# Decode path of the SSM stage: how the state-readout rows are turned into columns, and where the vector engine reads them

A Trainium2 kernel in raw Bass, reviewed for correctness before it was run.

## The reference

~~~python
import jax, jax.numpy as jnp
from jax import lax
import numpy as np
D_MODEL = 1024
BATCH = 1
SEQ = 256
DEPTH = 2
DEC_BATCH = 8
DEC_SEQ = 1
PAST_LEN = 1024
PAGE_SIZE = 128
N_A_LAYERS = DEPTH // 2
N_B_LAYERS = DEPTH - N_A_LAYERS
D_PLE = 256
D_FF = 2816
EPS = 1e-6
SSM_EXPAND = 2
D_INNER = SSM_EXPAND * D_MODEL
SSM_HEAD_DIM = 64
SSM_HEADS = D_INNER // SSM_HEAD_DIM
SSM_GROUPS = 8
HEADS_PER_GROUP = SSM_HEADS // SSM_GROUPS
D_STATE = 128
CONV_W = 4
CONV_DIM = D_INNER + 2 * SSM_GROUPS * D_STATE
SSD_CHUNK = 128
ATT_HEAD_DIM = 64
ATT_HEADS = D_MODEL // ATT_HEAD_DIM
ATT_KV_HEADS = 4
ATT_GROUP = ATT_HEADS // ATT_KV_HEADS
WINDOW = 128
Q_BLOCK = 128
ROPE_THETA = 10000.0
kernel_name = "yoco_mamba2_swa_sink_macaron_decoder_step"
F32 = jnp.float32
def rmsnorm(x, g):
    xf = x.astype(F32)
    y = xf * lax.rsqrt(jnp.mean(xf * xf, axis=-1, keepdims=True) + EPS)
    return (y * g.astype(F32)).astype(x.dtype)
def swiglu(x, wi, wo):
    gt, up = jnp.split(x @ wi, 2, axis=-1)
    return (jax.nn.silu(gt) * up) @ wo
def rope(x, pos):
    half = x.shape[-1] // 2
    inv = ROPE_THETA ** (-jnp.arange(half, dtype=F32) / half)
    ang = pos.astype(F32)[:, None] * inv[None, :]
    cos = jnp.cos(ang)[None, :, None, :]
    sin = jnp.sin(ang)[None, :, None, :]
    xf = x.astype(F32)
    x1, x2 = xf[..., :half], xf[..., half:]
    return jnp.concatenate([x1 * cos - x2 * sin, x2 * cos + x1 * sin], axis=-1).astype(x.dtype)
def ssd_scan(x, dt, a, bm, cm, h0):
    bsz, t_len = x.shape[:2]
    L = min(SSD_CHUNK, t_len)
    t_pad = -(-t_len // L) * L
    pad = t_pad - t_len
    if pad:
        def pw(arr):
            return jnp.pad(arr, [(0, 0), (0, pad)] + [(0, 0)] * (arr.ndim - 2))
        x, dt, bm, cm = pw(x), pw(dt), pw(bm), pw(cm)
    nc = t_pad // L
    G, E, P, N = SSM_GROUPS, HEADS_PER_GROUP, SSM_HEAD_DIM, D_STATE
    xf = x.astype(F32).reshape(bsz, nc, L, G, E, P)
    dtc = dt.astype(F32).reshape(bsz, nc, L, G, E)
    bc = bm.astype(F32).reshape(bsz, nc, L, G, N)
    cc = cm.astype(F32).reshape(bsz, nc, L, G, N)
    xdt = xf * dtc[..., None]
    cum = jnp.cumsum(dtc * a.reshape(G, E), axis=2)
    cum_t = jnp.moveaxis(cum, 2, -1)
    causal = jnp.tril(jnp.ones((L, L), dtype=bool))
    seg = cum_t[..., :, None] - cum_t[..., None, :]
    decay = jnp.exp(jnp.where(causal, seg, -jnp.inf))
    cb = jnp.einsum('bclgn,bcsgn->bcgls', cc, bc)
    y_intra = jnp.einsum('bcgels,bcsgep->bclgep', cb[:, :, :, None] * decay, xdt)
    cum_last = cum[:, :, -1]
    to_end = jnp.exp(cum_last[:, :, None] - cum)
    s_chunk = jnp.einsum('bclgn,bclgep->bcgepn', bc, xdt * to_end[..., None])
    def step(h, inp):
        s_c, dec_c = inp
        return h * dec_c[..., None, None] + s_c, h
    h_init = h0.astype(F32).reshape(bsz, G, E, P, N)
    h_last, h_in = lax.scan(step, h_init, (jnp.moveaxis(s_chunk, 1, 0), jnp.moveaxis(jnp.exp(cum_last), 1, 0)))
    h_in = jnp.moveaxis(h_in, 0, 1)
    y_inter = jnp.einsum('bclgn,bcgepn->bclgep', cc, h_in) * jnp.exp(cum)[..., None]
    y = (y_intra + y_inter).reshape(bsz, t_pad, SSM_HEADS, P)[:, :t_len]
    return y, h_last.reshape(bsz, SSM_HEADS, P, N)
def mamba2_mixer(u, w_in, conv_w, conv_b, dt_bias, a_log, d_skip, norm_g, w_out, ssm0, conv0):
    bsz, t_len, _ = u.shape
    z, xbc, dt_raw = jnp.split(u @ w_in, [D_INNER, D_INNER + CONV_DIM], axis=-1)
    xbc_full = jnp.concatenate([conv0.astype(xbc.dtype), xbc], axis=1)
    conv = conv_b + sum(xbc_full[:, k:k + t_len] * conv_w[k] for k in range(CONV_W))
    xbc_act = jax.nn.silu(conv)
    xs, bm, cm = jnp.split(xbc_act, [D_INNER, D_INNER + SSM_GROUPS * D_STATE], axis=-1)
    xs = xs.reshape(bsz, t_len, SSM_HEADS, SSM_HEAD_DIM)
    bm = bm.reshape(bsz, t_len, SSM_GROUPS, D_STATE)
    cm = cm.reshape(bsz, t_len, SSM_GROUPS, D_STATE)
    dt = jax.nn.softplus(dt_raw.astype(F32) + dt_bias.astype(F32))
    a = -jnp.exp(a_log.astype(F32))
    y, h_last = ssd_scan(xs, dt, a, bm, cm, ssm0)
    y = y + d_skip.astype(F32)[:, None] * xs.astype(F32)
    gated = y.reshape(bsz, t_len, D_INNER) * jax.nn.silu(z.astype(F32))
    gg = gated.reshape(bsz, t_len, SSM_GROUPS, D_INNER // SSM_GROUPS)
    gg = gg * lax.rsqrt(jnp.mean(gg * gg, axis=-1, keepdims=True) + EPS)
    out = (gg.reshape(bsz, t_len, D_INNER) * norm_g.astype(F32)).astype(u.dtype) @ w_out
    return out, h_last.astype(ssm0.dtype), xbc_full[:, -(CONV_W - 1):].astype(conv0.dtype)
def shared_kv(x, kv_norm, w_kv, k_norm, pos):
    bsz, t_len, _ = x.shape
    k, v = jnp.split(rmsnorm(x, kv_norm) @ w_kv, 2, axis=-1)
    k = k.reshape(bsz, t_len, ATT_KV_HEADS, ATT_HEAD_DIM)
    v = v.reshape(bsz, t_len, ATT_KV_HEADS, ATT_HEAD_DIM)
    return rope(rmsnorm(k, k_norm), pos), v
def window_attention(q, k_all, v_all, hist_valid, sinks):
    bsz, t_len = q.shape[:2]
    qb = Q_BLOCK if t_len % Q_BLOCK == 0 else t_len
    nb = t_len // qb
    kspan = qb + WINDOW
    starts = jnp.arange(nb) * qb
    kidx = starts[:, None] + jnp.arange(kspan)[None, :]
    tq = starts[:, None] + jnp.arange(qb)[None, :]
    kb = jnp.take(k_all, kidx, axis=1)
    vb = jnp.take(v_all, kidx, axis=1)
    qg = q.reshape(bsz, nb, qb, ATT_KV_HEADS, ATT_GROUP, ATT_HEAD_DIM)
    s = jnp.einsum('bnqkgd,bnskd->bnkgqs', qg, kb).astype(F32) * (ATT_HEAD_DIM ** -0.5)
    rel = (WINDOW + tq)[:, :, None] - kidx[:, None, :]
    mask = (rel >= 0) & (rel <= WINDOW)
    if not hist_valid:
        mask = mask & (kidx[:, None, :] >= WINDOW)
    s = jnp.where(mask[None, :, None, None], s, -jnp.inf)
    sink = jnp.broadcast_to(sinks.astype(F32).reshape(ATT_KV_HEADS, ATT_GROUP)[None, None, :, :, None, None], s.shape[:-1] + (1,))
    prob = jax.nn.softmax(jnp.concatenate([s, sink], axis=-1), axis=-1)[..., :-1]
    o = jnp.einsum('bnkgqs,bnskd->bnqkgd', prob.astype(vb.dtype), vb)
    return o.reshape(bsz, t_len, ATT_HEADS * ATT_HEAD_DIM)
def trunk(x, p, ssm0, conv0, k_hist, v_hist, pos0, hist_valid, w):
    bsz, t_len, _ = x.shape
    pos = pos0 + jnp.arange(t_len)
    new_ssm, new_conv = [], []
    k_all = v_all = None
    for i in range(DEPTH):
        x = x + 0.5 * swiglu(rmsnorm(x, w['ffn1_norm'][i]), w['ffn1_wi'][i], w['ffn1_wo'][i])
        h = rmsnorm(x, w['mix_norm'][i])
        if i < N_A_LAYERS:
            out, h_last, c_last = mamba2_mixer(h, w['ssm_in'][i], w['ssm_conv_w'][i], w['ssm_conv_b'][i], w['ssm_dt_bias'][i], w['ssm_a_log'][i], w['ssm_d'][i], w['ssm_norm'][i], w['ssm_out'][i], ssm0[i], conv0[i])
            new_ssm.append(h_last)
            new_conv.append(c_last)
        else:
            j = i - N_A_LAYERS
            q = (h @ w['w_q'][j]).reshape(bsz, t_len, ATT_HEADS, ATT_HEAD_DIM)
            q = rope(rmsnorm(q, w['q_norm'][j]), pos)
            out = window_attention(q, k_all, v_all, hist_valid, w['attn_sinks'][j]) @ w['w_o'][j]
        x = x + out
        x = x + 0.5 * swiglu(rmsnorm(x, w['ffn2_norm'][i]), w['ffn2_wi'][i], w['ffn2_wo'][i])
        gate = jax.nn.sigmoid(rmsnorm(x, w['ple_norm'][i]) @ w['ple_gate'][i])
        x = x + gate * (p[i] @ w['ple_proj'][i])
        if i == N_A_LAYERS - 1:
            k_new, v_new = shared_kv(x, w['kv_norm'], w['w_kv'], w['k_norm'], pos)
            k_all = jnp.concatenate([k_hist.astype(k_new.dtype), k_new], axis=1)
            v_all = jnp.concatenate([v_hist.astype(v_new.dtype), v_new], axis=1)
    return x, jnp.stack(new_ssm), jnp.stack(new_conv), k_all[:, -WINDOW:], v_all[:, -WINDOW:]
def setup_inputs(seed: int = 0) -> dict:
    key = jax.random.key(seed)
    ks = list(jax.random.split(key, 48))
    cnt = [0]
    def nk():
        cnt[0] += 1
        return ks[cnt[0] - 1]
    def nrm(shape, scale):
        return scale * jax.random.normal(nk(), shape, F32)
    def gain(shape):
        return 1.0 + nrm(shape, 0.02)
    dt0 = jnp.exp(jax.random.uniform(nk(), (N_A_LAYERS, SSM_HEADS), F32, np.log(1e-3), np.log(1e-1)))
    d = {
        'x_prompt': nrm((BATCH, SEQ, D_MODEL), 1.0),
        'x_sample': nrm((DEC_BATCH, DEC_SEQ, D_MODEL), 1.0),
        'state_ssm': nrm((N_A_LAYERS, DEC_BATCH, SSM_HEADS, SSM_HEAD_DIM, D_STATE), 0.5),
        'state_conv': nrm((N_A_LAYERS, DEC_BATCH, CONV_W - 1, CONV_DIM), 1.0),
        'cache_k': nrm((DEC_BATCH, WINDOW, ATT_KV_HEADS, ATT_HEAD_DIM), 1.0),
        'cache_v': nrm((DEC_BATCH, WINDOW, ATT_KV_HEADS, ATT_HEAD_DIM), 1.0),
        'p_prompt': nrm((DEPTH, BATCH, SEQ, D_PLE), 1.0),
        'p_sample': nrm((DEPTH, DEC_BATCH, DEC_SEQ, D_PLE), 1.0),
        'ffn1_norm': gain((DEPTH, D_MODEL)),
        'ffn1_wi': nrm((DEPTH, D_MODEL, 2 * D_FF), D_MODEL ** -0.5),
        'ffn1_wo': nrm((DEPTH, D_FF, D_MODEL), D_FF ** -0.5),
        'mix_norm': gain((DEPTH, D_MODEL)),
        'ffn2_norm': gain((DEPTH, D_MODEL)),
        'ffn2_wi': nrm((DEPTH, D_MODEL, 2 * D_FF), D_MODEL ** -0.5),
        'ffn2_wo': nrm((DEPTH, D_FF, D_MODEL), D_FF ** -0.5),
        'ple_norm': gain((DEPTH, D_MODEL)),
        'ple_gate': nrm((DEPTH, D_MODEL, D_MODEL), D_MODEL ** -0.5),
        'ple_proj': nrm((DEPTH, D_PLE, D_MODEL), D_PLE ** -0.5),
        'ssm_in': nrm((N_A_LAYERS, D_MODEL, D_INNER + CONV_DIM + SSM_HEADS), D_MODEL ** -0.5),
        'ssm_conv_w': nrm((N_A_LAYERS, CONV_W, CONV_DIM), CONV_W ** -0.5),
        'ssm_conv_b': nrm((N_A_LAYERS, CONV_DIM), 0.01),
        'ssm_dt_bias': dt0 + jnp.log(-jnp.expm1(-dt0)),
        'ssm_a_log': jnp.log(jax.random.uniform(nk(), (N_A_LAYERS, SSM_HEADS), F32, 1.0, 16.0)),
        'ssm_d': gain((N_A_LAYERS, SSM_HEADS)),
        'ssm_norm': gain((N_A_LAYERS, D_INNER)),
        'ssm_out': nrm((N_A_LAYERS, D_INNER, D_MODEL), D_INNER ** -0.5),
        'kv_norm': gain((D_MODEL,)),
        'w_kv': nrm((D_MODEL, 2 * ATT_KV_HEADS * ATT_HEAD_DIM), D_MODEL ** -0.5),
        'k_norm': gain((ATT_HEAD_DIM,)),
        'w_q': nrm((N_B_LAYERS, D_MODEL, ATT_HEADS * ATT_HEAD_DIM), D_MODEL ** -0.5),
        'q_norm': gain((N_B_LAYERS, ATT_HEAD_DIM)),
        'attn_sinks': nrm((N_B_LAYERS, ATT_HEADS), 1.0),
        'w_o': nrm((N_B_LAYERS, ATT_HEADS * ATT_HEAD_DIM, D_MODEL), (ATT_HEADS * ATT_HEAD_DIM) ** -0.5),
    }
    return d
def reference(x_prompt, x_sample, state_ssm, state_conv, cache_k, cache_v, p_prompt, p_sample,
              ffn1_norm, ffn1_wi, ffn1_wo, mix_norm, ffn2_norm, ffn2_wi, ffn2_wo,
              ple_norm, ple_gate, ple_proj,
              ssm_in, ssm_conv_w, ssm_conv_b, ssm_dt_bias, ssm_a_log, ssm_d, ssm_norm, ssm_out,
              kv_norm, w_kv, k_norm, w_q, q_norm, attn_sinks, w_o):
    w = {'ffn1_norm': ffn1_norm, 'ffn1_wi': ffn1_wi, 'ffn1_wo': ffn1_wo, 'mix_norm': mix_norm,
         'ffn2_norm': ffn2_norm, 'ffn2_wi': ffn2_wi, 'ffn2_wo': ffn2_wo,
         'ple_norm': ple_norm, 'ple_gate': ple_gate, 'ple_proj': ple_proj,
         'ssm_in': ssm_in, 'ssm_conv_w': ssm_conv_w, 'ssm_conv_b': ssm_conv_b, 'ssm_dt_bias': ssm_dt_bias,
         'ssm_a_log': ssm_a_log, 'ssm_d': ssm_d, 'ssm_norm': ssm_norm, 'ssm_out': ssm_out,
         'kv_norm': kv_norm, 'w_kv': w_kv, 'k_norm': k_norm, 'w_q': w_q, 'q_norm': q_norm,
         'attn_sinks': attn_sinks, 'w_o': w_o}
    bp = x_prompt.shape[0]
    ssm0_p = jnp.zeros((N_A_LAYERS, bp, SSM_HEADS, SSM_HEAD_DIM, D_STATE), x_prompt.dtype)
    conv0_p = jnp.zeros((N_A_LAYERS, bp, CONV_W - 1, CONV_DIM), x_prompt.dtype)
    kv0_p = jnp.zeros((bp, WINDOW, ATT_KV_HEADS, ATT_HEAD_DIM), x_prompt.dtype)
    y_prompt, ssm_p, conv_p, k_p, v_p = trunk(x_prompt, p_prompt, ssm0_p, conv0_p, kv0_p, kv0_p, 0, False, w)
    y_sample, ssm_s, conv_s, k_s, v_s = trunk(x_sample, p_sample, state_ssm, state_conv, cache_k, cache_v, PAST_LEN, True, w)
    return (y_prompt, y_sample, ssm_p, conv_p, k_p, v_p, ssm_s, conv_s, k_s, v_s)
_drawn_inputs = setup_inputs
def setup_inputs(seed=0):
    import zlib
    import numpy as np
    out = dict(_drawn_inputs(seed))
    spreads = {}
    factors = {'ffn1_norm': 4.184,
     'ffn2_norm': 7.418,
     'ple_norm': 200.0,
     'ssm_conv_b': 3.54,
     'ssm_d': 32.261,
     'ssm_norm': 4.169,
     'kv_norm': 7.723,
     'k_norm': 7.262,
     'q_norm': 34.507,
     'attn_sinks': 200.0}
    for name, (base, spread) in spreads.items():
        noise = np.random.default_rng([zlib.crc32(name.encode()), seed]).standard_normal(out[name].shape)
        drawn = base * np.exp(spread * noise) if base else spread * noise
        out[name] = __import__('jax').numpy.asarray(drawn.astype(out[name].dtype))
    for name, factor in factors.items():
        out[name] = (out[name] * factor).astype(out[name].dtype)
    return out
~~~

## The kernel before

This version passed the check below.

Parts that the change does not touch are left out, as marked.

~~~python
from contextlib import ExitStack
import numpy as np
import concourse.bass as bass
from concourse import mybir
F32 = mybir.dt.float32
F32R = mybir.dt.float32r
ACT = mybir.ActivationFunctionType
ALU = mybir.AluOpType
AX = mybir.AxisListType
P = 128
D = 1024
KT = D // P
T = 256
SEQS = 8
N = T + SEQS
FT = 2816 // P
EPS = 1e-6
HEADS = 32
XT = 16
G = 8
CT = 32
WINDOW = 128
AH = 16
RING = 4
UNIT = KT * P
HALF = UNIT // 2
WARM = 30
PAD = 16
LOW = FT * N + PAD
SCALE = 64 ** -0.5
STAGES = [("f1i0", 2 * FT), ("f1o0", FT), ("sin", 49), ("sout", XT), ("f2i0", 2 * FT), ("pp0", 2), ("f2o0", FT), ("pg0", 8),
          ("f1i1", 2 * FT), ("kv", 4), ("f1o1", FT), ("q", 8), ("pp1", 2), ("o", 8), ("f2i1", 2 * FT), ("f2o1", FT), ("pg1", 8)]
NU = sum(n for _, n in STAGES)
# ... lines 34 to 42 left out
BSTAGE = {"f1o0": 0, "sout": 1, "f2o0": 2, "f1o1": 3, "o": 4, "f2o1": 5}
NORM = {"f1i0": 0, "sin": 1, "f2i0": 2, "pg0": 3, "f1i1": 4, "q": 5, "f2i1": 6, "pg1": 7}
POOLED = ["sin", "f2i0", "pg0", "f1i1", "q", "f2i1", "pg1"]
XREADY = {"f1i0": 0, "sin": 8, "f2i0": 16, "pg0": 24, "f1i1": 32, "q": 40, "f2i1": 48, "pg1": 56}
HREADY = {"f1o0": 0, "sout": FT, "f2o0": FT + XT, "f1o1": 2 * FT + XT, "o": 3 * FT + XT, "f2o1": 3 * FT + XT + 8}
C_ID, C_TRI, C_ONE, C_BLK, C_ROT, C_COS, C_SIN, C_MASK = 0, 128, 256, 384, 512, 640, 640 + N, 640 + 2 * N
C_IND, C_SEL = C_MASK + 384, C_MASK + 388
C_EPS = C_SEL + G
C_WIN = C_EPS + 1
C_EPQ = C_WIN + 38
C_SGN = C_EPQ + 1
NC_ = C_SGN + 1
G_F1, G_MIX, G_F2, G_PLE, G_KV = 0, 16, 32, 48, 64
V_CW, V_CB, V_D, V_NG, V_ALOG, V_DTB, V_KN, V_QN, V_SINKD, V_SINK = 72, 200, 232, 248, 264, 265, 266, 267, 268, 269
V_QS = 269 + AH
NV = V_QS + 1
DT_STEPS = 10
ATANH = (0.14006083166778943, 0.14000885871391391, 0.20010764547514603, 0.33333208128558084)
Z_FIRST = [0, 1, 2]
Z_AFTER = {0: [3, 4], 1: [5], 2: [6], 3: [7], 4: [8], 5: [9], 6: [10], 7: [11, 12, 13, 14, 15]}
SIN = [("dt", 0)] + [("z", _t) for _t in Z_FIRST]
for _g in range(G):
    SIN += [("conv", 4 * _g + _k) for _k in range(4)] + [("z", _t) for _t in Z_AFTER[_g]]
CONV_TILE = [t_ for _g in range(G) for t_ in (16 + _g, 24 + _g, 2 * _g, 2 * _g + 1)]
LAST_CONV = [SIN.index(("conv", 4 * _g + 3)) for _g in range(G)]
PRE_AT = 7
CHUNK_AT = [14, 17, 21, 25, 30, 35, 41, 46]
DEC_CONV_AT = [e_ + 1 for e_ in LAST_CONV]
DEC_SILU_AT = [e_ + 2 for e_ in LAST_CONV]
DEC_PROD_AT = [14] + [e_ + 3 for e_ in LAST_CONV[1:]]
DEC_AT = [16, 19, 23, 27, 32, 37, 43, 46]
GATE_AT = [19, 22, 26, 30, 36, 46, 48, 50]
NORM_AT = [t_ + 1 for t_ in GATE_AT]
SUMS_AT = [t_ + (g_ in (1, 3, 4)) for g_, t_ in enumerate(NORM_AT)]
ROOT_AT = [SUMS_AT[3], NORM_AT[7]]
APPLY_AT = 43
SLOTS = ROOT_AT[1] + 1
SPREAD_AT = [7, 8]
# ... lines 81 to 93 left out
PAIRS = 8
Q_ROUNDS = [U0["q"] // RING, (U0["q"] + 6 + PAIRS) // RING + 1]
QUERY_BANK = [0, 1, 3, 1, 0, 1, 0, 1]
EMBED_BANK = [0, 1, 2, 1, 2, 1, 6, 5]
FIRST_EMBED_BANK = [4, 5, 6, 7] + [(A0["pp0"] + _m) % 4 for _m in range(4)]
POOL_SQUARES = 3
# ... lines 100 to 103 left out
def trunk_kernel(nc, weights, xT, g1, pT, cst, vec, convst, ssm0, kcT, vc_in, ck, cv,
                 y_out, ssm_p, conv_t, kv_p, ssm_s, conv_h, k_old, v_old, kv_new):
    dtx_rows = nc.dram_tensor("dtx_rows", (G, SEQS * 256), F32, kind="Internal").ap()
    stat_rows = nc.dram_tensor("stat_rows", (G, N), F32, kind="Internal").ap()
    with ExitStack() as ctx:
        def sb(name, shape, dt=F32):
            return ctx.enter_context(nc.sbuf_tensor(name, shape, dt))
        def sem(name):
            return ctx.enter_context(nc.semaphore(name))
# ... lines 113 to 119 left out
        with nc.sbuf_tensor("under", [P, 2 * FT * N + PAD], F32) as under:
# ... lines 121 to 124 left out
            isc = under[:, LOW + 18 * N:LOW + 18 * N + 256]
            crow = under[:, LOW + 18 * N + 256:LOW + 18 * N + 512]
            c_pad = [under[:, LOW + 18 * N + 512 + 258 * b:LOW + 18 * N + 770 + 258 * b] for b in range(2)]
            late_b5 = under[:, LOW + 14 * N:LOW + 14 * N + 2048]
# ... lines 129 to 136 left out
        with nc.sbuf_tensor("xh2", [P, KT, N], F32R) as xh2, nc.sbuf_tensor("xl2", [P, KT, N], F32R) as xl2:
# ... lines 138 to 148 left out
        bank = [ctx.enter_context(nc.psum_tensor(f"bank{b}", [P, 512], F32)) for b in range(4)]
        scores_ = ctx.enter_context(nc.psum_tensor("bank45", [P, 2, 512], F32))
        bank += [scores_[:, 0, :], scores_[:, 1, :]]
        turned = ctx.enter_context(nc.psum_tensor("bank67", [P, 2, 512], F32))
        bank += [turned[:, 0, :], turned[:, 1, :]]
        ident, tri, ones = cs[:, C_ID:C_ID + P], cs[:, C_TRI:C_TRI + P], cs[:, C_ONE:C_ONE + P]
        eps = cs[:, C_EPS:C_EPS + 1]
        blk, rot = cs[:, C_BLK:C_BLK + P], cs[:, C_ROT:C_ROT + P]
# ... lines 157 to 210 left out
        dec_sel = sem("dec_sel")
        dec_read = sem("dec_read")
        dec_y = sem("dec_y")
        dtx_tr = sem("dtx_tr")
# ... lines 215 to 299 left out
        da_bc = sb("da_bc", [P, SEQS, HEADS])
        da_d = sb("da_d", [P, XT, SEQS])
        dt_d = sb("dt_d", [P, XT, SEQS])
        dtx_d = sb("dtx_d", [P, G, SEQS, 2])
# ... lines 304 to 328 left out
        w1 = [guf[:, 576 + 16 * b:592 + 16 * b].rearrange("p (k s) -> p k s", k=2) for b in range(2)]
        w2 = [guf[:, 608 + 16 * b:624 + 16 * b].rearrange("p (k s) -> p k s", k=2) for b in range(2)]
        hwork = guf[:, 512:768].rearrange("p (k s) -> p k s", k=CT)
        st = guf[:, 768:768 + N]
# ... lines 333 to 402 left out
        def _(pe):
# ... lines 404 to 512 left out
            def key_turn():
# ... lines 514 to 517 left out
                for c in range(2):
                    for n_ in range(2):
                        mm = pe.transpose(bank[5][:, 256 * c + 128 * n_:256 * c + 128 * n_ + 128], vf[:, n_, 128 * c:128 * c + 128], ident)
                mm.then_inc(v_tr, 1)
            def turn(t):
# ... lines 523 to 558 left out
            def transposes(t):
# ... lines 560 to 564 left out
                for b in range(2):
                    for n_ in range(3):
                        mm = pe.transpose(bank[6 + b][:, 128 * n_:128 * n_ + 128], probs[t % 2][:, b, 128 * n_:128 * n_ + 128], ident)
                mm.then_inc(p_tr, 1)
            def weighted_sum(t):
# ... lines 570 to 584 left out
            def decode_scores():
# ... lines 586 to 588 left out
                for q in range(SEQS):
                    for kp in range(2):
                        c_ = 512 * kp + 64 * q
                        pe.matmul(bank[0][64 * kp:64 * kp + 64, 0:128], spread_q[:, c_:c_ + 64], kc[:, kp, q, :], start=q == 0, stop=q == SEQS - 1)
                pe.wait_ge(dec_d, 1)
                pe.matmul(bank[0][:, 128:129], prod, ones[:, 0:1], start=True, stop=True).then_inc(dec_p, 1)
            def decode_turn():
                pe.wait_ge(dec_d, 2)
                pe.transpose(bank[0][:, 256:384], dP[:, 0:128], ident)
                pe.matmul(bank[0][:, 384:512], ones, dgP, start=True, stop=True).then_inc(dec_p, 1)
            def decode_values(kp):
                pe.wait_ge(dec_d, 3)
                for q in range(SEQS):
                    for b in range(2):
                        c_ = 32 * kp + 4 * q
                        r_ = 64 * kp + 32 * b + 4 * q
                        mm = pe.matmul(bank[0][64 * b:64 * b + 64, c_:c_ + 4], vc[:, q, 64 * (2 * kp + b):64 * (2 * kp + b) + 64],
                                       pTd[:, r_:r_ + 4], start=True, stop=True)
                if kp == 1:
# ... lines 608 to 675 left out
                        if j == 0:
                            if m == 1:
                                pe.wait_ge(dtx_row, 1)
                            pe.wait_ge(a_free, A0[stage] + 1)
                        else:
                            pe.wait_ge(a_free, A0[stage] + m + 1)
                        for k in range(2):
                            mm = split_products(bank[FIRST_EMBED_BANK[4 * j + m]][:, 0:N], s, 2 * m + k, ph[:, k, :], pl[:, k, :], k == 0, k == 1)
                        mm.then_inc(unit_used if m == 3 else pj_done, 1)
            def embed_piece(n):
                j, m = n // 4, n % 4
                pe.wait_ge(pl_ready, 2)
                pe.wait_ge(lo_ready, U0["pp1"] + j + 1)
                if n < 2:
                    pe.wait_ge(a_free, A0["q"] + 7 + n + 4)
                elif n == 2:
                    pe.wait_ge(m_ready, PAIRS)
                elif n < 6:
                    pe.wait_ge(a_free, A0["pp1"] + n - 2 + 1 + 4)
                elif n == 6:
                    pe.wait_ge(p_read, PAIRS - 1)
                else:
                    pe.wait_ge(s_exp, PAIRS)
                for k in range(2):
                    mm = split_products(bank[EMBED_BANK[n]][:, 0:N], (U0["pp1"] + j) % RING, 2 * m + k, ph[:, k, :], pl[:, k, :], k == 0, k == 1)
                mm.then_inc(unit_used if m == 3 else pj_done, 1)
            def chunk_in(k):
                g, c = k // 2, k % 2
                r = slice(128 * c, 128 * c + 128)
                if c == 0:
                    pe.wait_ge(conv_act, 4 * g + 4)
                if k > 0:
                    pe.wait_ge(ssd_read, k)
                    pe.wait_ge(ssd_cb, k)
                pe.matmul(bank[4][:, 0:128], xact[:, 16 + g, r], xact[:, 24 + g, r], start=True, stop=True)
                pe.transpose(bank[4][:, 128:256], xact[:, 16 + g, r], ident)
                pe.transpose(bank[4][:, 256:384], xact[:, 2 * g, r], ident)
                pe.transpose(bank[4][:, 384:512], xact[:, 2 * g + 1, r], ident).then_inc(ssd_in, 1)
                pe.wait_ge(ssd_sel, k + 1)
                diff = bank[5][:, 0:512]
                if k == 0:
                    pe.wait_ge(pre_const, 1)
                    pe.matmul(diff, ident_r, mask_r.unsqueeze(1).to_broadcast([P, 4, P]), start=True, stop=False, skip_group_check=True)
                else:
                    pe.wait_ge(mask_set, k)
                pe.matmul(diff, diffLg[k % 2], diffR[c], start=False, stop=True, skip_group_check=True).then_inc(ssd_diff, 1)
            def chunk_out(k):
                g, c = k // 2, k % 2
                yb = bank[6]
                pe.wait_ge(ssd_mm, k + 1)
                if k == 0:
                    pe.wait_ge(pre_a, 3)
                if g >= 1 and c == 0:
                    pe.wait_ge(ssd_y, g)
                for h in range(4):
                    pe.matmul(yb[64 * (h % 2):64 * (h % 2) + 64, 256 * (h // 2) + 128 * c:256 * (h // 2) + 128 * c + 128],
                              xdt[k % 2][:, 64 * h:64 * h + 64], Dm[k % 2][:, 128 * h:128 * h + 128],
                              start=h < 2, stop=c == 0, skip_group_check=True)
                if k > 0:
                    pe.wait_ge(ssd_carry, k)
                mm = pe.matmul(bank[3][:, 0:256], cbb[k % 2][:, 128:256], xte[k % 2], start=True, stop=True)
                if c == 1:
                    mm = pe.matmul(bank[3][:, 256:512], xact[:, 24 + g, 128:256], h1, start=True, stop=True)
                mm.then_inc(ssd_part, 1)
            def add_inter(g):
                pe.wait_ge(ssd_isc, g + 1)
                for n_ in range(2):
                    mm = pe.matmul(bank[6][:, 256 * n_ + 128:256 * n_ + 256], isc[:, 128 * n_:128 * n_ + 128], ident,
                                   start=False, stop=True, skip_group_check=True)
                mm.then_inc(ssd_tr, 1)
            def decode_rows(g):
                pe.wait_ge(h0_landed[H0_BUF[g]], 16 * h0_turn(g))
                pe.wait_ge(dec_act, g + 1)
                if g > 0:
                    pe.wait_ge(dec_copied, g)
                else:
                    pe.wait_ge(pre_a, 3)
                for q in range(SEQS):
                    mm = pe.matmul(bank[7][32 * (q % 4):32 * (q % 4) + 32, 0:256], c_pad[g % 2][:, 32 * q:32 * q + 32],
                                   h0buf[H0_BUF[g]][:, 256 * q:256 * q + 256], start=q < 4, stop=q >= 4)
                mm.then_inc(h0_used, 1)
            def decode_columns(g):
                pe.wait_ge(dec_copied, g + 1)
                pe.wait_ge(dec_prod, g + 1)
                if g > 0:
                    pe.wait_ge(dec_read, g)
                if DEC_AT[g] + 1 > NORM_AT[3]:
                    pe.wait_ge(gated_std, 1)
                c_ = N + 24 * g
                for t in range(2):
                    pe.matmul(bank[2][:, c_ + 8 * t:c_ + 8 * t + 8], crow[:, 128 * t:128 * t + 128],
                              ident.rearrange("p (j w) -> p w j", w=32)[:, 0:2, :], start=True, stop=True)
                pe.matmul(bank[2][:, c_ + 16:c_ + 24], ones, bc_d[:, g, :], start=True, stop=True).then_inc(dec_sel, 1)
            def norm_sums(g):
                if g < G - 1:
                    pe.wait_ge(gated_pair, g + 1)
                else:
                    pe.wait_ge(gated_sq, G)
                pe.wait_ge(dec_read, [d_ + 1 < SUMS_AT[g] for d_ in DEC_AT].count(True))
                if g >= 4:
                    pe.wait_ge(gated_std, 1)
                rows = bank[2][32 * (g % 4):32 * (g % 4) + 32, 0:N]
                tiles = 1 if g < G - 1 else 2
                for k in range(tiles):
                    mm = pe.matmul(rows, ones[:, 0:32], gsq[:, k, :], start=k == 0, stop=k == tiles - 1)
                mm.then_inc(gated_sum, 1)
            def sin_unit(j):
                u, _, s = unit(U0["sin"], 0, j)
                out = bank[sin_bank(j)]
                pe.wait_ge(lo_ready, u + 1)
                if j < 7:
                    pe.wait_ge(b_free, sin_bank(j) + 1)
                else:
                    pe.wait_ge(a_free, A0["sin"] + (j - 2 if j < 9 else j + 3))
                for k in range(KT):
                    mm = split_products(out[:, 0:N], s, k, xh[:, k, :], xl[:, k, :], k == 0, k == KT - 1)
                mm.then_inc(unit_used, 1)
            def pre_tokens():
                pe.wait_ge(dt_a_step, 6)
                pe.transpose(bank[4][:, 0:64], dd[:, 0:128], ident[0:64, 0:64])
                pe.transpose(bank[4][:, 64:128], dd[:, 128:256], ident[0:64, 0:64]).then_inc(pre_p, 1)
            def pre_sums():
                pe.wait_ge(pre_d, 1)
                for c in range(2):
                    dta = da4[c][:, 0:HEADS]
                    pe.matmul(bank[5][:, 64 * c:64 * c + 32], tri, dta, start=True, stop=True)
                    pe.matmul(bank[5][:, 64 * c + 32:64 * c + 64], ones, dta, start=True, stop=True)
                    mm = pe.matmul(bank[2][:, 128 * c:128 * c + 128], da4[c], tri, start=True, stop=True)
                mm.then_inc(pre_p, 1)
                pe.wait_ge(pre_d, 2)
                pe.matmul(bank[7][:, 0:256], ones[32:64, :], dgl[32:64], start=True, stop=True)
                pe.matmul(bank[6][:, 0:256], ones[0:32, :], dgl[0:32], start=True, stop=True).then_inc(pre_p, 1)
            def dtx_rows_out():
                pe.wait_ge(b_free, 8 * 1 + 6)
                pe.wait_ge(dec_prod, G)
                pe.transpose(bank[5][:, 0:P], dtx_d[:, :, :, :].rearrange("p g s t -> p (g s t)"), ident).then_inc(dtx_tr, 1)
            warm_up()
            ffn_in("f1i0", None)
            stage_b("f1o0", FT, "sin")
            for s_ in range(len(SIN)):
                if s_ == 1:
                    unit_pair("sin", 0)
                elif s_ > 1:
                    sin_unit(s_)
                if s_ == PRE_AT:
                    pre_tokens()
                if s_ == PRE_AT + 3:
                    pre_sums()
                for g in range(G):
                    if s_ == CHUNK_AT[g] + 3:
                        add_inter(g)
                if s_ in DEC_AT:
                    decode_rows(DEC_AT.index(s_))
                for g in range(G):
                    if s_ == CHUNK_AT[g]:
                        chunk_in(2 * g)
                    if s_ == CHUNK_AT[g] + 1:
                        chunk_in(2 * g + 1)
                        chunk_out(2 * g)
                    if s_ == CHUNK_AT[g] + 2:
                        chunk_out(2 * g + 1)
                if s_ in SUMS_AT:
                    norm_sums(SUMS_AT.index(s_))
                if s_ - 1 in DEC_AT:
                    decode_columns(DEC_AT.index(s_ - 1))
            pe.wait_ge(ssd_read, 2 * G)
            pe.wait_ge(ssd_exp, 2 * G)
            sout_part(0, (4, 5, 7))
            add_inter(G - 1)
            pe.wait_ge(a_free, A0["f2i0"] + 4)
            sout_part(0, (1, 0))
            sout_part(1, (4, 5))
            norm_sums(G - 2)
            sout_part(1, (7, 1, 0))
            pe.wait_ge(ssd_carry, 2 * G)
            sout_part(0, (3,))
            pe.wait_ge(ssd_y, G)
            sout_part(0, (6,))
            norm_sums(G - 1)
            sout_part(1, (3, 6))
            sout_part(2, (4, 5, 7, 1, 0, 3, 6))
            pe.wait_ge(gated_std, 2)
# ... lines 858 to 915 left out
        def _(act):
# ... lines 917 to 1105 left out
            def copy_rows(g):
                act.wait_ge(h0_used, g + 1)
                if g > 0:
                    act.wait_ge(dec_sel, g)
                act.activation(crow, bank[7][:, 0:256], ACT.Copy).then_inc(dec_copied, 1)
            def high_z(t):
                act.wait_ge(gn_ready, t + 1)
# ... lines 1113 to 1124 left out
            for s_ in range(SLOTS):
# ... lines 1126 to 1165 left out
                if s_ == PRE_AT + 5:
# ... lines 1167 to 1172 left out
                    for b in range(2):
                        hs = slice(64 * b, 64 * b + 64)
                        spread = lambda ps: ps[hs, 0:256].rearrange("p (s k b) -> p b k s", s=SEQS, b=2)[:, b]
                        act.activation(da_d[hs, :, :], spread(bank[6]), ACT.Exp)
                        ins = act.activation(dt_d[hs, :, :], spread(bank[7]), ACT.Copy)
                    ins.then_inc(pre_a, 1)
# ... lines 1179 to 1277 left out
            act.activation(vtok, bank[5][:, :].rearrange("p (c n) -> p c n", c=2), ACT.Copy).then_inc(v_tok, 1)
            act.activation(ident_r, ident, ACT.Copy)
            act.activation(mask_all, mask, ACT.Copy).then_inc(mask_ready, 1)
            ahead("q", 0, 0)
# ... lines 1282 to 1324 left out
        def _(dve):
# ... lines 1326 to 1508 left out
            for m in range(POOL_SQUARES + 1, KT):
                dve.wait_ge(sq_ready, m - POOL_SQUARES + 1)
                link(dve, dve_step, steps, dve.tensor_tensor(rest, rest, sq3[:, m, :], ALU.add))
            dve.wait_ge(first_part, 1)
            dve.tensor_tensor(sq3[:, 0, :], sq3[:, 0, :], rest, ALU.add).then_inc(first_sum, 1)
            low_unit(*unit(0, 0, 3))
            ffn_in("f1i0", "f1o0", 0)
            ahead_all("f1o0", FT)
            add_b("f1o0", FT, 0.5, G_MIX, "sin")
            dve.memset(xraw[:, :, 0:3], 0.0)
            t_, e_, m_, r_, q_, s2_, a_ = (xact[:, 8 + k, 0:66] for k in range(7))
            n_dt = [0]
            def dt_step(ins):
                link(dve, dt_d_step, n_dt, ins)
            def dt_take():
                dve.wait_ge(unit_used, U0["sin"] + 1 + RING)
                for q in range(4):
                    r, c = slice(32 * q, 32 * q + 32), slice(66 * q, 66 * q + 66)
                    ins = dve.tensor_tensor(t_[r], bank[0][r, c], rstd[r, c], ALU.mult)
                ins.then_inc(a_free, 1)
            def dt_series(ks):
                for k in ks:
                    dt_step(dve.scalar_tensor_tensor(out=a_, in0=a_, scalar=k, in1=s2_, op0=ALU.add, op1=ALU.mult))
            def dt_start():
                dve.wait_ge(dt_a_step, 5)
                dt_step(dve.reciprocal(r_, r_))
                dt_step(dve.tensor_tensor(q_, e_, r_, ALU.mult))
                dt_step(dve.tensor_tensor(s2_, q_, q_, ALU.mult))
                dt_step(dve.tensor_scalar(a_, s2_, ATANH[0], None, ALU.mult))
            def dt_end():
                dt_step(dve.scalar_tensor_tensor(out=a_, in0=a_, scalar=1.0, in1=q_, op0=ALU.add, op1=ALU.mult))
                dt_step(dve.scalar_tensor_tensor(out=a_, in0=a_, scalar=2.0, in1=m_, op0=ALU.mult, op1=ALU.add))
                dt_step(dve.tensor_scalar(t_, a_, avec[:, :], -1.0, ALU.mult, ALU.mult))
                assert n_dt[0] == DT_STEPS
            def conv_in(s_, c):
                if c >= 4:
                    dve.wait_ge(tail_copied, c - 3)
                take(xraw[:, c % 4, 3:3 + N], "sin", s_)
            def conv_taps(c):
                out, xr = xact[:, CONV_TILE[c], 0:T], xraw[:, c % 4, :]
                dve.wait_ge(conv_first, c + 1)
                for k in range(3):
                    if k > 0:
                        dve.wait_ge(conv_sum, 3 * c + k)
                    dve.scalar_tensor_tensor(out=out, in0=xr[:, k:k + T], scalar=vs[:, V_CW + CT * k + c:V_CW + CT * k + c + 1], in1=out,
                                             op0=ALU.mult, op1=ALU.add).then_inc(conv_sum, 1)
            def z_take(s_, t):
                if t == 8:
                    dve.wait_ge(hist_ready, 1)
                    dve.wait_ge(conv_out, 16)
                take(zs[:, t, :], "sin", s_)
            def pre_tokens():
                dve.wait_ge(pre_p, 1)
                for c in range(2):
                    dve.tensor_copy(dtT[c], bank[4][:, 64 * c + 32:64 * c + 64])
                    ins = dve.tensor_copy(da4[c].rearrange("p (k h) -> p k h", k=4), bank[4][:, 64 * c:64 * c + 32].unsqueeze(1).to_broadcast([P, 4, HEADS]))
                ins.then_inc(pre_d, 1)
                for k in (0, 32):
                    ins = dve.tensor_tensor(dgl[k:k + 32], ident[k:k + 32, k:k + 32].unsqueeze(1).to_broadcast([32, SEQS, HEADS]),
                                            dd[k:k + 32, T:N].unsqueeze(2).to_broadcast([32, SEQS, HEADS]), ALU.mult)
                ins.then_inc(pre_d, 1)
            def pre_sums():
                dve.wait_ge(pre_p, 2)
                cum_ps = bank[5][:, 0:128].rearrange("p (c k h) -> p c k h", c=2, k=2)
                dve.tensor_copy(tok[:, :, 0, :], cum_ps[:, :, 0, :])
                link(dve, dve_step, steps, dve.tensor_copy(tok[:, :, 2, :], cum_ps[:, :, 1, :]))
                dve.tensor_tensor(tok[:, :, 1, :], tok[:, :, 2, :], tok[:, :, 0, :], ALU.subtract).then_inc(pre_d, 1)
                dve.wait_ge(pre_a, 1)
                for k in (32, 96):
                    ins = dve.tensor_tensor(cum4[k:k + 32], bank[2][k:k + 32, 0:256], cum4[k:k + 32].bitcast(F32), ALU.subtract)
                link(dve, dve_step, steps, ins)
            def pre_diff(c):
                R = diffR[c].rearrange("p (k l) -> p k l", k=4)
                ind = lambda n0, n1: cs[n0:n1, C_IND:C_IND + 4].unsqueeze(2).to_broadcast([n1 - n0, 4, P])
                cum_ = cum4[:, P * c:P * c + P].bitcast(F32)
                dve.tensor_tensor(R[0:64], cum_[0:64].unsqueeze(1).to_broadcast([64, 4, P]), ind(0, 64), ALU.mult)
                ins = dve.tensor_scalar(diffL[c][64:128], cum_[64:128], -1.0, None, ALU.mult)
                ins.then_inc(pre_d, 1)
            def pre_decode():
                dve.wait_ge(pre_a, 2)
                dve.tensor_tensor(tok[:, :, 1, :], tok[:, :, 1, :], small[:, N:N + 64].rearrange("p (c h) -> p c h", c=2), ALU.mult).then_inc(tok_ready, 1)
            def decode_read(g):
                dve.wait_ge(dec_sel, g + 1)
                if g == 0:
                    dve.wait_ge(pre_a, 3)
                if g >= 2:
                    dve.wait_ge(dec_y, g - 1)
                c_ = N + 24 * g
                dve.tensor_tensor(w1[g % 2], bank[2][:, c_ + 16:c_ + 24].unsqueeze(1).to_broadcast([P, 2, SEQS]),
                                  dtx_d[:, g].rearrange("p s t -> p t s"), ALU.mult)
                dve.tensor_tensor(w2[g % 2], bank[2][:, c_:c_ + 16].rearrange("p (k s) -> p k s", k=2), da_d[:, 2 * g:2 * g + 2, :], ALU.mult).then_inc(dec_read, 1)
            def by_head(a):
                return a.rearrange("p (h w) -> p h w", h=4)
            def heads(a):
                return a.unsqueeze(2).to_broadcast([P, 4, 64])
            def chunk_in(k):
                g, c = k // 2, k % 2
                dve.wait_ge(ssd_cb, k + 1)
                if k == 0:
                    dve.wait_ge(tok_ready, 1)
                if k >= 2:
                    dve.wait_ge(ssd_part, k - 1)
                dve.tensor_tensor(by_head(xdt[k % 2]), by_head(bank[4][:, 256:512]), heads(dtT[c][:, 4 * g:4 * g + 4]), ALU.mult)
                dve.tensor_tensor(by_head(xte[k % 2]), by_head(bank[4][:, 256:512]), heads(tok[:, c, 1, 4 * g:4 * g + 4]), ALU.mult).then_inc(ssd_read, 1)
            def carry(k):
                g, c = k // 2, k % 2
                dve.wait_ge(ssd_part, k + 1)
                if c == 0:
                    dve.tensor_copy(h1, bank[3][:, 0:256]).then_inc(ssd_carry, 1)
                    return
                if g > 0:
                    dve.wait_ge(ssd_tr, g)
                dve.tensor_tensor(by_head(isc), by_head(bank[3][:, 256:512]), heads(tok[:, 1, 0, 4 * g:4 * g + 4]), ALU.mult).then_inc(ssd_isc, 1)
                link(dve, dve_step, steps, dve.tensor_tensor(by_head(h1), by_head(h1), heads(tok[:, 1, 2, 4 * g:4 * g + 4]), ALU.mult))
                if g >= 2:
                    dve.wait_ge(st_out[g % 2], 16 * (g // 2))
                dve.tensor_tensor(state[:, g % 2, :], h1, bank[3][:, 0:256], ALU.add).then_inc(ssd_carry, 1)
            def decay(k):
                dve.wait_ge(ssd_exp, k + 1)
                dve.tensor_tensor(by_head(Dm[k % 2]), by_head(Dm[k % 2]), cbb[k % 2][:, 0:128].unsqueeze(1).to_broadcast([P, 4, P]), ALU.mult).then_inc(ssd_mm, 1)
            def finish(g):
                dve.wait_ge(ssd_tr, g + 1)
                for n_ in range(2):
                    xt_ = xact[:, 2 * g + n_, 0:T]
                    ins = dve.scalar_tensor_tensor(out=xt_, in0=xt_, scalar=vs[:, V_D + 2 * g + n_:V_D + 2 * g + n_ + 1],
                                                   in1=bank[6][:, 256 * n_:256 * n_ + 256], op0=ALU.mult, op1=ALU.add)
                ins.then_inc(ssd_y, 1)
            def low_z(t):
                dve.wait_ge(hh_ready, HREADY["sout"] + t + 1)
                dve.tensor_tensor(hl[:, t, :], zs[:, t, :], hh[:, t, :].bitcast(F32), ALU.subtract).then_inc(hl_ready, 1)
            def gate(g):
                dve.wait_ge(z_silu, 2 * g + 2)
                dve.wait_ge(dec_y, g + 1)
                dve.wait_ge(ssd_y, g + 1)
                dve.tensor_tensor(zs[:, 2 * g:2 * g + 2, :], zs[:, 2 * g:2 * g + 2, :], xact[:, 2 * g:2 * g + 2, :], ALU.mult).then_inc(gated, 1)
            def invert_stats(b):
                dve.wait_ge(gated_std, b + 1)
                dve.reciprocal(st, st).then_inc(stat_ready, 1)
            def normed(t):
                dve.scalar_tensor_tensor(out=zs[:, t, :], in0=zs[:, t, :], scalar=vs[:, V_NG + t:V_NG + t + 1],
                                         in1=xact[:, t // 2 * 2, :], op0=ALU.mult, op1=ALU.mult).then_inc(gn_ready, 1)
            for s_ in range(SLOTS):
                kind, i = SIN[s_] if s_ < len(SIN) else ("", 0)
                last, li = SIN[s_ - 1] if 0 < s_ <= len(SIN) else ("", 0)
                if kind == "dt":
                    row_factor("sin")
                    dt_take()
                    ahead("sin", 0, 0)
                if kind == "conv":
                    conv_in(s_, i)
                if kind == "z":
                    z_take(s_, i)
                if s_ - 2 in DEC_AT:
                    decode_read(DEC_AT.index(s_ - 2))
                if last == "conv":
                    conv_taps(li)
                chunks = s_ == CHUNK_AT[0] - 1 or s_ in CHUNK_AT[1:] or s_ - 1 in CHUNK_AT or s_ - 2 in CHUNK_AT
                if 0 < s_ < len(SIN) and not chunks:
                    ahead("sin", 0, s_)
                if s_ == 1:
                    dt_start()
                if s_ == 2:
                    dt_series(ATANH[1:])
                if s_ == 3:
                    dt_end()
                if s_ == PRE_AT + 1:
                    pre_tokens()
                if s_ == PRE_AT + 3:
                    pre_sums()
                if s_ == PRE_AT + 4:
                    pre_diff(0)
                    pre_diff(1)
                if s_ == PRE_AT + 6:
                    pre_decode()
                if s_ in GATE_AT[:G - 1]:
                    gate(GATE_AT.index(s_))
                for g in range(G - 1):
                    if s_ == CHUNK_AT[g] + 3:
                        finish(g)
                for g in range(G):
                    if s_ == (CHUNK_AT[g] if g > 0 else CHUNK_AT[0] - 1):
# ... lines 1690 to 1763 left out
            def decode_prob():
# ... lines 1765 to 1767 left out
                link(dve, dve_step, steps, dve.tensor_scalar(dP, dP, dm[:, 4:5], None, ALU.mult))
                dve.tensor_scalar(dgP, ident, dP[:, 128:129], None, ALU.mult).then_inc(dec_d, 1)
            def maxima(t):
                p = t % 2
# ... lines 1772 to 1844 left out
        def _(pool):
# ... lines 1846 to 1882 left out
            pool.wait_ge(hist_ready, 1)
            pool.tensor_copy(ident_r, ident)
            link(pool, pool_step, steps, pool.tensor_scalar(mask_r, tri, -1.0, 1e30, ALU.add, ALU.mult))
            for c in range(2):
# ... lines 1887 to 1908 left out
            def dec_outputs(g):
                tiles = slice(2 * g, 2 * g + 2)
                pool.wait_ge(dec_read, g + 1)
                link(pool, pool_step, steps, pool.tensor_tensor(t1d[:, tiles, :], t1d[:, tiles, :], w1[g % 2], ALU.add))
                pool.tensor_tensor(xact[:, tiles, T:N], t1d[:, tiles, :], w2[g % 2], ALU.add).then_inc(dec_y, 1)
            def pair_squares(g):
                pool.wait_ge(gated_sq, g + 1)
# ... lines 1916 to 2035 left out
            def spread_queries(kp):
                pool.wait_ge(roped, 4 * kp + 4)
                for b in range(2):
                    c_ = 512 * kp + 32 * b
                    ins = pool.tensor_scalar(spread_q[:, c_:c_ + 68 * SEQS].rearrange("p (s w) -> p s w", w=68)[:, :, 0:4],
                                             qf[:, 4 * kp:4 * kp + 4, T:N].rearrange("p i s -> p s i"), blk[:, 64 * b:64 * b + 1], None, ALU.mult)
                ins.then_inc(dec_q, 1)
# ... lines 2043 to 2104 left out
def kernel(**inputs):
# ... lines 2106 to 2111 left out
    weights = np.concatenate([
        ffn_units(a["ffn1_wi"][0]), in_b(a["ffn1_wo"][0]),
        in_a(np.tile(ssm_in[:, 6144:6176], (1, 4))), *[(conv_units[CONV_TILE[i]] if kind == "conv" else z_units[i])[None] for kind, i in SIN[1:]],
# ... lines 2115 to 2128 left out
    v += [np.tile(a["ssm_a_log"][0], 4)[:, None], np.tile(a["ssm_dt_bias"][0], 4)[:, None]]
    v += [np.tile(a["k_norm"], 2)[:, None], np.tile(a["q_norm"][0], 2)[:, None]]
# ... lines 2131 to 2133 left out
    v += [np.tile(a["q_norm"][0].reshape(2, 32)[::-1].reshape(64), 2)[:, None]]
# ... lines 2135 to 2146 left out
    ins = {k: nc.dram_tensor(k, v_.shape, mybir.dt.from_np(v_.dtype), kind="ExternalInput").ap() for k, v_ in arrays.items()}
    shapes = {"y": (P, KT, N), "ssm_p": (P, 2048), "conv_t": (P, CT, 3 + SEQS), "kv_p": (2, P, 2, 128), "ssm_s": (G, P, 2048),
              "conv_h": (P, CT, 2, SEQS), "k_old": (SEQS, WINDOW - 1, 256), "v_old": (SEQS, WINDOW - 1, 256), "kv_new": (2, P, 2, SEQS)}
    outs = {k: nc.dram_tensor("out_" + k, s, F32, kind="ExternalOutput").ap() for k, s in shapes.items()}
# ... lines 2151 to 2168 left out
~~~

## The change

For each group, the decode step computes C·h0 rows for eight samples in bank 7 and copies them to `crow`. It then needs them with channels on partitions. This version replaces the two column-selecting matmuls into bank 2 with two ordinary 128×128 transposes into the unused upper half of bank 7. The vector engine picks the eight useful columns with a strided view while it multiplies by `da_d`.

~~~diff
--- before.py
+++ after.py
@@ -762,10 +762,9 @@
                 if DEC_AT[g] + 1 > NORM_AT[3]:
                     pe.wait_ge(gated_std, 1)
                 c_ = N + 24 * g
                 for t in range(2):
-                    pe.matmul(bank[2][:, c_ + 8 * t:c_ + 8 * t + 8], crow[:, 128 * t:128 * t + 128],
-                              ident.rearrange("p (j w) -> p w j", w=32)[:, 0:2, :], start=True, stop=True)
+                    pe.transpose(bank[7][:, 256 + 128 * t:384 + 128 * t], crow[:, 128 * t:128 * t + 128], ident)
                 pe.matmul(bank[2][:, c_ + 16:c_ + 24], ones, bc_d[:, g, :], start=True, stop=True).then_inc(dec_sel, 1)
             def norm_sums(g):
                 if g < G - 1:
                     pe.wait_ge(gated_pair, g + 1)
@@ -1595,9 +1594,10 @@
                     dve.wait_ge(dec_y, g - 1)
                 c_ = N + 24 * g
                 dve.tensor_tensor(w1[g % 2], bank[2][:, c_ + 16:c_ + 24].unsqueeze(1).to_broadcast([P, 2, SEQS]),
                                   dtx_d[:, g].rearrange("p s t -> p t s"), ALU.mult)
-                dve.tensor_tensor(w2[g % 2], bank[2][:, c_:c_ + 16].rearrange("p (k s) -> p k s", k=2), da_d[:, 2 * g:2 * g + 2, :], ALU.mult).then_inc(dec_read, 1)
+                dve.tensor_tensor(w2[g % 2].rearrange("p k (i j) -> p k i j", i=2), bank[7][:, 256:512].rearrange("p (k j w) -> p k w j", k=2, w=32)[:, :, 0:2, :],
+                                  da_d[:, 2 * g:2 * g + 2, :].rearrange("p k (i j) -> p k i j", i=2), ALU.mult).then_inc(dec_read, 1)
             def by_head(a):
                 return a.rearrange("p (h w) -> p h w", h=4)
             def heads(a):
                 return a.unsqueeze(2).to_broadcast([P, 4, 64])
~~~

## The check

The check is the build for the chip, then a run in the instruction-level simulator with its race detector on. The run must end, and the outputs must be finite and agree with the reference within bounds. The ways it can end:

A. it passes
B. a data race: two accesses to the same memory (SBUF, PSUM or DRAM) that nothing orders, a PSUM bank conflict among them
C. a semaphore race: a wait that different increments can meet, or an increment or clear that is not ordered with a wait and can change what the wait sees
D. deadlock or hang: instructions wait on each other for ever, whether the build finds the cycle, the simulator stops, or the run times out
E. NaN or inf turns up in an output or on the way
F. wrong values: finite, but they differ from the reference by more than the check allows
G. a read of memory that was never written or still holds another tile's data, or an access out of bounds
H. the build refuses the kernel: no space, an operand or instruction that the hardware rules do not allow, or a check of the builder such as low-precision accumulation
I. the chip stops the program with an error

## The review, before the run

**Layout (safe).** `decode_rows` puts sample q in row 32·(q%4) + q//4, the order the old `ident` view selected. After the transpose that row is column 256 + 128k + 32j + w, with j = q%4 and w = q//4. The view `"p (k j w) -> p k w j"`, cut to w in 0:2, gives [P,2,2,4]. `w2` and `da_d` split s as 4i + j, so the elements match.

**Operands (safe).** The PSUM pattern has three free dimensions, which the vector form should accept. Only one tensor input comes from PSUM. The fp32 transpose form is used elsewhere in the kernel. All 128 rows of `crow` are written, since every 32-row strip gets an M=32 product.

**`crow` (safe).** `copy_rows(g)` waits `dec_sel >= g`. The increment sits on the last PE instruction of `decode_columns`, after both transposes.

**Upper half of bank 7, transpose against the previous read (safe).** `decode_columns(g)` waits `dec_read >= g`. It also waits `dec_copied >= g + 1`, so ACT has left the bank.

**Written bits (safe).** The accumulation in `decode_rows` is closed before the transposes start, so their clearing harms no open group.

**Semaphore counts (safe).** `dec_sel`, `dec_read` and `dec_copied` each still get one increment per group. No wait was added, so there is no new cycle.

**Bank 7, next rows against the vector read (least trusted).** Before, only ACT read the rows in bank 7 in this loop, and `pe.wait_ge(dec_copied, g)` in `decode_rows` was enough. Now DVE reads bank 7 in `decode_read(g)`. `decode_rows(g+1)` writes columns 0:256 of the same bank on all four quadrants and has no `dec_read` wait. That wait stands in `decode_columns(g+1)`, one slot later. The Trainium skill's PSUM page says engines must be kept apart by bank and quadrant, so disjoint columns do not help. For bank 2 the code honours this: `norm_sums` waits `dec_read` although its columns differ.

Something else might order the pair, so each gap needs checking. PE runs `decode_rows` at DEC_AT = 16, 19, 23, 27, 32, 37, 43, 46, and DVE runs `decode_read` two slots after each. From j = 9 the `a_free` wait in `sin_unit(j)` appears to cover DVE takes only through slot j−2.

- Groups 3→4, 4→5, 5→6: gaps of 5, 5 and 6, so `a_free` alone orders them.
- Groups 1→2, 2→3: gap 4. PE `chunk_in(5)` and `chunk_in(7)` wait `ssd_read`. DVE makes that increment at the end of slots 21 and 25, after `decode_read`. Ordered by luck.
- Group 0→1: gap 3. It is ordered only if DVE's `decay(2)` falls in slot 18, which is not shown; `chunk_out(2)` waits on it.
- Group 6→7: `decode_columns(6)` is in PE slot 44, `decode_read(6)` in DVE slot 45 and `decode_rows(7)` in PE slot 46. Between them PE issues only `sin_unit(45)` and `sin_unit(46)`, covering takes through 44. No chunk work or `norm_sums` falls there, since CHUNK_AT goes 41 to 46 and SUMS_AT goes 38 to 47. The remaining waits, `h0_landed`, `dec_act >= 8` and `dec_copied >= 7`, are not produced by DVE's slot-45 read. Nothing visible orders this pair.

DVE slot 44 also carries `conv_taps`, `finish(6)` and `ahead`, so PE can plausibly reach `decode_rows(7)` while the read is pending.

**Bank 7 after the loop (doubtful).** `sout_part(0, (4, 5, 7))` apparently fills N = 264 columns, overlapping columns 256 and 257 that `decode_read(7)` needs in DVE slot 48. The visible waits before it include `ssd_read` and `ssd_exp`, plus `chunk_out(15)` on `ssd_mm` and `ssd_carry`. This is safe only if `decay(15)`, `carry(14)` or a hidden wait in `sout_part` falls after that read.

**Numerics.** Selection by the identity and a transpose give the same values, so no drift is expected.

The visible code leaves an unordered PE write and DVE read in one PSUM bank.

A 0.12, B 0.79, C 0.01, D 0.01, E 0.01, F 0.03, G 0.01, H 0.02, I 0.00

Forecast: B

## The result

The version failed with a data race.

~~~text
PsumBankConflict: PSUM bank conflict (core 0): PE WRITE(bank67) and the earlier DVE READ(bank67) both use PSUM bank 7, partitions 0-31, and nothing orders them: the earlier instruction is DVE instruction #306 and engine PE is only synchronized with DVE instructions through #302. Two engines may not access one 2048-byte PSUM bank within the same 32-partition quadrant at the same time, reads included and whether or not their bytes overlap (here partitions 0-127 on DVE and 0-31 on PE): the bank is one single-ported RAM per partition and the hardware does not arbitrate. On trn2 the NEFF runs to completion and NRT reports TRAINIUM_NC_ERROR_TYPE_PSUM_COLLISION (NRT_EXEC_COMPLETED_WITH_ERR, code 1004), a colliding read can return corrupted data and a colliding Activation or DVE write is mostly dropped; measured for every pairing of a PE write, an Activation read or write and a DVE read or write in one block, clean across quadrants and across banks. Order the two with a semaphore wait, or put them on different banks. (neuron-cc's scheduler fences such pairs, in a pass concourse does not run; Tile serializes the accesses to each PSUM bank.)
Prior Instruction I-8671 : DVE TensorTensor out=[dt.float32@gu_set+608:[[1056, 128], [1, 16]]] in=[dt.float32@bank67_set+768:[[1024, 128], [128, 2], [1, 2], [32, 4]], dt.float32@da_d_set:[[128, 128], [1, 16]]] op=AluOpType.mult  update:S[dec_read]++1
Current Instruction I-1473 :  PE Matmult wait:S[dec_copied]>=1 out=[dt.float32@bank67_set+512:[[1024, 32], [1, 256]]] in=[dt.float32@under_set+2112:[[11632, 128], [1, 256]], dt.float32@under_set+11346:[[11632, 128], [1, 32]]] start_tensor_calc=True stop_tensor_calc=False tile_size=(128, 32) tile_position=(0, 0) 
~~~

## The repair

A later version passed the same check. Against the failing version:

~~~diff
--- before.py
+++ after.py
@@ -742,18 +742,19 @@
                 for n_ in range(2):
                     mm = pe.matmul(bank[6][:, 256 * n_ + 128:256 * n_ + 256], isc[:, 128 * n_:128 * n_ + 128], ident,
                                    start=False, stop=True, skip_group_check=True)
                 mm.then_inc(ssd_tr, 1)
             def decode_rows(g):
                 pe.wait_ge(h0_landed[H0_BUF[g]], 16 * h0_turn(g))
                 pe.wait_ge(dec_act, g + 1)
                 if g > 0:
                     pe.wait_ge(dec_copied, g)
+                    pe.wait_ge(dec_read, g)
                 else:
                     pe.wait_ge(pre_a, 3)
                 for q in range(SEQS):
                     mm = pe.matmul(bank[7][32 * (q % 4):32 * (q % 4) + 32, 0:256], c_pad[g % 2][:, 32 * q:32 * q + 32],
                                    h0buf[H0_BUF[g]][:, 256 * q:256 * q + 256], start=q < 4, stop=q >= 4)
                 mm.then_inc(h0_used, 1)
             def decode_columns(g):
                 pe.wait_ge(dec_copied, g + 1)
                 pe.wait_ge(dec_prod, g + 1)
@@ -833,20 +834,22 @@
                         chunk_out(2 * g)
                     if s_ == CHUNK_AT[g] + 2:
                         chunk_out(2 * g + 1)
                 if s_ in SUMS_AT:
                     norm_sums(SUMS_AT.index(s_))
                 if s_ - 1 in DEC_AT:
                     decode_columns(DEC_AT.index(s_ - 1))
             pe.wait_ge(ssd_read, 2 * G)
             pe.wait_ge(ssd_exp, 2 * G)
-            sout_part(0, (4, 5, 7))
+            sout_part(0, (4, 5))
             add_inter(G - 1)
+            pe.wait_ge(dec_read, G)
+            sout_part(0, (7,))
             pe.wait_ge(a_free, A0["f2i0"] + 4)
             sout_part(0, (1, 0))
             sout_part(1, (4, 5))
             norm_sums(G - 2)
             sout_part(1, (7, 1, 0))
             pe.wait_ge(ssd_carry, 2 * G)
             sout_part(0, (3,))
             pe.wait_ge(ssd_y, G)
             sout_part(0, (6,))
~~~

## Which parts matter

Each of these was run through the same check:

- only the part of the repair at lines 751 to 751 (from `else:`) of the failing version: failed with a data race ("PsumBankConflict: PSUM bank conflict (core 0): DVE READ(bank67) and the earlier PE WRITE(bank67) both use PSUM bank 7, partitions 0-31, and nothing orders them: the earlier instruction is PE instruction #3088 and engine DVE is only synchronized with PE instructions through #3073. Two engines may not access one 2048-byte PSUM bank within the same 32-partition quadrant at the same time, reads included and whether or not their bytes overlap (here partitions 0-127 on PE and 0-127 on DVE): the bank is one single-ported RAM per partition and the hardware does ")
- only the part of the repair at lines 842 to 844 (from `sout_part(0, (4, 5, 7))`) of the failing version: failed with a data race, as before

## Why

**The fault.** The change gave PSUM bank 7 a second reader and left the wait that guards the bank as it was. Before it, in the decode loop only ACT read the rows, in `act.activation(crow, bank[7][:, 0:256], ACT.Copy)`. For that, `pe.wait_ge(dec_copied, g)` in `decode_rows` was enough. Now DVE also reads `bank[7][:, 256:512]` in `decode_read(g)`, and `decode_rows` itself has no wait for that read. Of the two functions, `decode_columns` alone waits on `dec_read`, one slot after the rows are written.

**Which pair the tool caught.** The earlier instruction reads `da_d_set` at offset 0, which is `da_d[:, 2 * g:2 * g + 2, :]` with g = 0, so it is the `w2` product of `decode_read(0)`. The later one is a PE matmul with `wait:S[dec_copied]>=1`. `decode_columns(0)` has that wait too, but this matmul reads `under_set+11346`, which is `c_pad[1]`, so it is `decode_rows(1)`. Its output at `bank67_set+512`, on partitions 0-31, is the first strip, q = 0.

With DEC_AT starting 16, 19, the order is:

- PE runs `decode_columns(0)` in slot 17.
- DVE runs `decode_read(0)` in slot 18. It is released by `dec_sel`.
- PE runs `decode_rows(1)` in slot 19, after waits on `h0_landed`, `dec_act` and `dec_copied`. None of these follows the DVE read.

The read is DVE instruction #306, and PE is synchronized only through #302. PE had already passed `chunk_out(2)` in slot 18, which waits for `ssd_mm` of 3. So `decay(2)` must lie at or before #302 and cannot order the pair. The columns 0:256 and 256:512 are disjoint, but the conflict is judged by bank and quadrant.

**The second place.** After the loop, `sout_part(0, (4, 5, 7))` appears to use bank 7, and no line shown before it waits on `dec_read` for the last `decode_read`. The body of `sout_part` is left out.

**The repair.** Two parts are needed, and the runs decide it.

- `pe.wait_ge(dec_read, g)` in `decode_rows` alone removes the reported order. The run then fails on the opposite one: a DVE read of bank 7 after an unordered PE write covering partitions 0-127. That message, as printed, gives the write as PE instruction #3088 but shows no operands. The write fits `sout_part` into bank 7 against `decode_read(7)`, because the other part of the repair guards exactly that.
- The wait `pe.wait_ge(dec_read, G)` before `sout_part(0, (7,))` alone leaves the first conflict, and the run fails as before.

Both are cures. `dec_read` is incremented once per group, on the very instruction that reads bank 7, so each wait holds PE until the read has ended. Neither adds a cycle in the lines shown: `decode_read(g - 1)` needs `dec_sel` of g, which PE issues in `decode_columns(g - 1)`, earlier in its order.

Splitting off `sout_part(0, (4, 5))` looks like a way to keep PE busy. Putting the wait ahead of the unsplit call is not run.

**Not settled.** Whether groups 6 and 7 would also have raced is not shown. Neither is whether `sout_part` overwrites columns that `decode_read(7)` still needs.

## On a chip

Yes, whenever the two accesses overlap in time. The Trainium skill's PSUM page reports that a TensorE write and a VectorE access in one bank and quadrant raise `PSUM_COLLISION` (status 1004) even at disjoint columns, and that colliding reads mostly return wrong data. No hardware run of this kernel is shown.

## The review in hindsight

The forecast was right, and so was its mechanism. The deciding step was to list the readers of bank 7 anew: "Now DVE reads bank 7 in `decode_read(g)`", and then to find that `decode_rows(g+1)` "has no `dec_read` wait". It did not accept the disjoint columns as an answer, and it pointed to the kernel's own care over bank 2.

It also named the second place, `sout_part(0, (4, 5, 7))` after the loop, which fits the conflict left when only the first half of the repair was applied.

Its emphasis differs from the run in one respect. It rested its case on groups 6 to 7, and called 0 to 1 "ordered only if DVE's `decay(2)` falls in slot 18, which is not shown". The tool reported 0 to 1. That condition hung on lines left out, so the review could not close it. The run shows that `decay(2)` comes too early to help.

## What to carry to other kernels

When a change moves data to the free part of a PSUM bank, list every engine that now touches the bank. For each new access, find the neighbouring accesses by other engines, before and after it, to any column of that bank and quadrant, reads included, and quote the wait between them. Do the same for the next user of the bank after the loop: here each part of the repair alone still failed, and the two together passed. Order that comes from how the slots happen to fall can hold for one gap between groups and fail for another.
